# A change to a kernel

A Trainium2 kernel in raw Bass. Each change is traced through the code before it is run; then its result is given, and at the end why.

## The inputs

From the reference program:

~~~python
D_MODEL = 1024
BATCH = 1
SEQ = 1024
DEPTH = 1
CHUNK = 64
Q_BLOCK = 128
MEM_LEN = 256
NORM_EPS = 1e-6
MIX_WIDTH = D_MODEL
MLA_WIDTH = MIX_WIDTH // 2
RWKV_WIDTH = MIX_WIDTH - MLA_WIDTH
MLA_HEADS = 8
MLA_V_DIM = MLA_WIDTH // MLA_HEADS
MLA_NOPE_DIM = MLA_V_DIM
MLA_ROPE_DIM = MLA_NOPE_DIM // 2
MLA_Q_RANK = 3 * D_MODEL // 16
MLA_KV_RANK = D_MODEL // 8
ROPE_THETA = 10000.0
RWKV_HEAD = 64
RWKV_HEADS = RWKV_WIDTH // RWKV_HEAD
DECAY_RANK = 32
ICL_RANK = 32
GATE_RANK = 96
VRES_RANK = 32
GN_EPS = 64e-5
CA_HEADS = 4
CA_HEAD_DIM = D_MODEL // CA_HEADS
D_FF = 4 * D_MODEL
MLA_COLS = MLA_Q_RANK + MLA_KV_RANK + MLA_ROPE_DIM
RWKV_COLS0 = 3 * RWKV_WIDTH + DECAY_RANK + ICL_RANK + GATE_RANK
RWKV_COLS = RWKV_COLS0 + VRES_RANK
IN_COLS0 = MLA_COLS + RWKV_COLS0
IN_COLS = MLA_COLS + RWKV_COLS
kernel_name = "hybrid_mla_rwkv7_stream_encoder"
~~~

The reference program's inputs, by name, type and shape:

~~~text
x: float32 [1, 1024, 1024]
mem: float32 [1, 256, 1024]
positions: int32 [1, 1024]
mix_norm: float32 [1, 1024]
w_in_first: float32 [1024, 2048]
w_in_rest: float32 [0, 1024, 2080]
shift_mu_first: float32 [1696]
shift_mu_rest: float32 [0, 1728]
mla_q_norm: float32 [1, 192]
mla_w_uq: float32 [1, 192, 768]
mla_kv_norm: float32 [1, 128]
mla_w_ukv: float32 [1, 128, 1024]
mla_out_norm: float32 [1, 512]
rwkv_w0: float32 [1, 512]
rwkv_w2: float32 [1, 32, 512]
rwkv_a0: float32 [1, 512]
rwkv_a2: float32 [1, 32, 512]
rwkv_g2: float32 [1, 96, 512]
rwkv_v0: float32 [0, 512]
rwkv_v2: float32 [0, 32, 512]
rwkv_k_k: float32 [1, 512]
rwkv_k_a: float32 [1, 512]
rwkv_r_k: float32 [1, 8, 64]
rwkv_ln_w: float32 [1, 512]
rwkv_ln_b: float32 [1, 512]
w_out: float32 [1, 1024, 1024]
ca_norm: float32 [1, 1024]
mem_norm: float32 [1024]
ca_wq: float32 [1, 1024, 1024]
ca_wkv: float32 [1, 1024, 2048]
ca_wo: float32 [1, 1024, 1024]
mlp_norm: float32 [1, 1024]
mlp_w_up: float32 [1, 1024, 4096]
mlp_w_down: float32 [1, 4096, 1024]
final_norm: float32 [1024]
~~~

## The kernel

This version passes the check below. Parts that the changes do not touch are left out, as marked.

~~~python
from contextlib import ExitStack
import math
import numpy as np
import concourse.bass as bass
from concourse import mybir
F32 = mybir.dt.float32
F32R = mybir.dt.float32r
I32 = mybir.dt.int32
ACT = mybir.ActivationFunctionType
ALU = mybir.AluOpType
AX_X = mybir.AxisListType.X
P = 128
D = 1024
S = 1024
KT = D // P
NW = S // P
HALF = 512
MEM = 256
CH = 64
# ... lines 20 to 36 left out
V_MIX, V_CA, V_MLP, V_FIN, V_MEM, V_MU = 0, 8, 16, 24, 32, 40
V_QN, V_KVN, V_ON = 56, 58, 59
V_W0, V_A0, V_KK, V_KA, V_RK, V_LW, V_LB = 63, 67, 71, 75, 79, 83, 87
NV = 91
# ... lines 41 to 44 left out
U_IN, U_OUT, U_MK, U_MV, U_Q, U_O, U_MLP = 0, 16, 24, 32, 40, 48, 56
# ... lines 46 to 65 left out
    half = ROPE // 2
# ... lines 67 to 88 left out
def fill_plan():
    plan, left, u, half, owed = {}, 24, FILL, 1, 0
    for h in range(MLA_HEADS):
        for slot in range(len(QUOTA)):
# ... lines 93 to 96 left out
            end = None
            if u < U_OUT and left == 0:
                end = (u, half)
# ... lines 100 to 102 left out
FILLS, UNFILLED = fill_plan()
class Steps:
    def __init__(self, semaphore, names):
        self.sem, self.names, self.n = semaphore, names, len(names)
# ... lines 107 to 115 left out
def build(nc, x_t, mem_t, pos, wall, vecs, con_d, headw, wv_d, lora_d, out_t):
    with ExitStack() as ctx:
# ... lines 118 to 127 left out
        def sem(name):
            return ctx.enter_context(nc.semaphore(name))
        xn, sa = overlay(("xn", [P, KT, 2, S], F32R), ("sa", [P, 16384], F32))
        proj, hid, sbx, memr = overlay(("proj", [P, 16, S], F32), ("hid", [P, KT, 2, S], F32R),
                                       ("sbx", [P, 16384], F32), ("memr", [P, 16384], F32R))
        H = sb("H", [P, KT, S])
        wraw, sc_w = overlay(("wraw", [P, 2, KT * P], F32), ("sc_w", [P, 2048], F32))
        wsp, sc_s = overlay(("wsp", [P, 2, KT, 2, P], F32R), ("sc_s", [P, 4096], F32))
        con = sb("con", [P, NCON])
        vec = sb("vec", [P, NV])
        omu = sb("omu", [P, 16])
# ... lines 139 to 141 left out
        step = sb("step", [P, S])
        tmp = sb("tmp", [P, 2, S])
        ssum = sb("ssum", [P, S])
# ... lines 145 to 149 left out
        PS = ctx.enter_context(nc.psum_tensor("PS", [P, 8, HALF], F32))
        def two(b):
            return PS[:, b:b + 2, :].rearrange("p a n -> p (a n)")
        def win(w):
            return slice(P * w, P * w + P)
        hs_ = H[:, :, :].rearrange("p k t -> p (k t)")
# ... lines 156 to 168 left out
        headw_sb = ssum[:, 0:640]
        wv_sb = ssum[:, 640:768]
        o_places = [hs_[:, 7168:8192], proj[:, T_K, :], proj[:, T_K + 1, :], o_stage[:, :]]
        o_dram = nc.dram_tensor("o_dram", (PAIRS, P, S), F32, kind="Internal").ap()
        def place(n):
            return sa[:, 1024 * n:1024 * n + 1024]
        def rows4(ap):
            return [ap[:, HALF * k:HALF * k + HALF].rearrange("p (w n) -> p w n", w=4) for k in range(2)]
        rAR = [sa[:, 2048 * n:2048 * n + 2048].rearrange("p (w a t) -> p w a t", w=NW, a=2) for n in range(2)]
# ... lines 178 to 183 stand in the diff
        rAL = [rows4(hs_[:, 0:1024]) + rows4(place(15)), rows4(hs_[:, 1024:2048]) + rows4(hs_[:, 2048:3072])]
        rXX = [hs_[:, 3072 + 512 * w:3584 + 512 * w].rearrange("p (a h n) -> p a h n", a=2, h=2)
               for w in range(NW)]
# ... lines 187 to 221 left out
        con_loaded, vec_loaded = sem("con_loaded"), sem("vec_loaded")
        x_loaded = [sem(f"x_loaded{k}") for k in range(KT)]
        raw_loaded = [sem("raw_loaded0"), sem("raw_loaded1")]
# ... lines 225 to 229 left out
        half_ready, half_free = sem("half_ready"), sem("half_free")
        o_stored, o_loaded = sem("o_stored"), sem("o_loaded")
        mask_made, step_made = sem("mask_made"), sem("step_made")
        stored = sem("stored")
        vec_made = sem("vec_made")
        w_split = sem("w_split")
        w_head = sem("w_head")
# ... lines 237 to 243 stand in the diff
            sem("nsum_ready"), sem("var_ready"), sem("std_ready"), sem("rstd_ready"), sem("nb_ready"))
        scaled = sem("scaled")
        head_ready = sem("head_ready")
        xn_ready = sem("xn_ready")
# ... lines 248 to 255 stand in the diff
        MP_DVE = Steps(sem("mla_pre_dve"), ["posf", "ang", "turns", "m1", "r1", "m2", "r2", "clamp", "abs",
                                            "one", "csc", "css", "var1", "var", "rstd", "kr1", "kr2", "kr",
                                            "cq0", "cq1", "ckv"])
# ... lines 259 to 353 left out
        def _(sp):
            def weights(u0, n):
                with sp.Fori(0, n // 2) as i:
                    for k in range(2):
                        if U_MK + 2 <= u0 <= U_Q + 1:
                            sp.wait_ge(mem_split, 2 * i + (u0 - U_MK - 1 + k))
                        else:
# ... lines 361 to 371 stand in the diff
            def head_weights(p):
                if p == 0:
                    sp.wait_ge(nsum_ready, 1)
                else:
# ... lines 376 to 389 stand in the diff
            head_weights(1)
            for u in range(11, 15):
                weight(u)
            head_weights(2)
            store_o(0)
            weight(15)
            store_o(1)
            head_weights(3)
            def lora_first(n):
                if n >= 1:
                    sp.wait_ge(P_PE.sem, P_PE.at(f"la1_{n - 1}", -1))
                else:
                    sp.wait_ge(acc_ready, U_OUT + 2)
# ... lines 403 to 444 left out
            sp.wait_ge(xn_ready, KT + PAIRS)
            for kt in range(KT):
                sp.dma_start(H[:, kt, :], x_t[kt]).then_inc(x_loaded[kt], 16)
# ... lines 448 to 450 left out
            for kt in range(KT):
                sp.wait_ge(out_scaled, kt + 1)
                sp.dma_start(out_t[kt], proj[:, kt, :]).then_inc(stored, 16)
            sp.wait_ge(stored, 16 * KT)
        @block.gpsimd
        def _(pool):
            def split_weights(u0, n):
                with pool.Fori(0, n // 2) as i:
                    for k in range(2):
                        raw = wraw[:, k, :].rearrange("p (k n) -> p k n", k=KT)
                        pool.wait_ge(raw_loaded[k], 16 * (i + (u0 // 2 + 1)))
                        pool.wait_ge(acc_ready, 2 * i + (u0 + k + 1))
                        nc.gpsimd.sem_inc(pool_turn, 1)
                        nc.gpsimd.tensor_copy(wsp[:, k, :, 0, :], raw).then_inc(w_head, 1)
                        pool.wait_ge(w_head, 2 * i + (by_pool(u0) + k + 1))
                        nc.gpsimd.tensor_tensor(wsp[:, k, :, 1, :], raw, wsp[:, k, :, 0, :].bitcast(F32),
# ... lines 467 to 475 stand in the diff
                if p >= 1:
                    pool.wait_ge(o_stored, 16 * p)
                o_all = mO[p % 2].rearrange("p w n -> p (w n)")
# ... lines 479 to 482 left out
            def prep(n, s):
                i = n % 2
                wt = rW.rearrange("p (c t) -> p c t", c=NC)[:, :, CH - 1:CH].broadcast_to([P, NC, CH])
# ... lines 486 to 492 left out
                if s == 13:
                    pool.wait_ge(P_DVE.sem, P_DVE.at(f"kt_{n}", -1))
                    nc.gpsimd.tensor_tensor(rKh[i].rearrange("p (c t) -> p c t", c=NC),
                                            proj[:, T_K + n, :].rearrange("p (c t) -> p c t", c=NC), wt,
# ... lines 497 to 501 left out
                                            ALU.mult).then_inc(P_POOL.sem, P_POOL.one(f"bh_{n}"))
            for p in range(PAIRS):
                pair_norm(p)
# ... lines 505 to 510 stand in the diff
                for g in range(NW // 2):
                    for k in range(2):
                        w, i = 2 * g + k, k
# ... lines 514 to 531 left out
            pool.wait_ge(acc_free, U_Q + 4)
            pool.wait_ge(xn_ready, 3 * KT)
            with pool.Fori(0, CA_HEADS // 2) as i:
                for a in range(2):
                    if a == 1:
                        pool.wait_ge(acc_free, U_O + 2)
                    pool.wait_ge(C_PE.sem, C_PE.at(f"o{2 * a + 1}", i - 1))
                    nc.gpsimd.sem_inc(pool_turn, 1)
                    for k in range(2):
                        nc.gpsimd.tensor_copy(cQh[a][:, k, :], cQ[:, bass.ds(4 * i + (2 * a + k), 1), :].rearrange(
                            "p a t -> p (a t)")).then_inc(ca_stage, 1)
                    for k in range(2):
                        nc.gpsimd.tensor_copy(cVh[a][:, k, :], cV[:, k, bass.ds(512 * i + 256 * a, 256)]).then_inc(
                            ca_stage, 1)
            split_weights(U_O, UNITS - U_O)
        @block.tensor
        def _(pe):
            nc.tensor.sem_inc(acc_ready, 2)
            nc.tensor.sem_inc(C_PE.sem, C_PE.n)
            def gemm(u0, n, src, ready):
# ... lines 552 to 586 stand in the diff
                    pe.wait_ge(half_free, u - 4)
                elif half == 1:
                    pe.wait_ge(acc_free, u + 2)
                elif u < FILL:
                    pe.wait_ge(acc_free, u + 2)
                else:
                    pe.wait_ge(half_free, u - 3)
                for kt in range(KT):
                    for a, b in ((0, 0), (0, 1), (1, 0)):
                        last = nc.tensor.matmul(PS[:, bank, :], wsp[:, u % 2, kt, a, :],
                                                xn[:, kt, b, HALF * half:HALF * half + HALF],
                                                start=(kt == 0 and (a, b) == (0, 0)), stop=(kt == KT - 1 and a == 1))
                        if kt == KT - 1 and a == 1:
                            last.then_inc(acc_ready if half == 0 else half_ready, 1)
# ... lines 601 to 617 left out
            pe.wait_ge(acc_free, 4 + 2)
# ... lines 619 to 995 left out
            with pe.Fori(0, 4) as i:
                for k in range(2):
                    pe.wait_ge(mem_split, 2 * i + (k + 1))
                    pe.wait_ge(acc_free, 2 * i + (U_MK + k + 1))
# ... lines 1000 to 1004 left out
                    last.then_inc(acc_ready, 1)
# ... lines 1006 to 1011 left out
            for u in range(8):
                pe.wait_ge(mem_split, 8 + u + 1)
                pe.wait_ge(acc_free, U_MV + u + 1)
# ... lines 1015 to 1018 left out
                last.then_inc(acc_ready, 1)
# ... lines 1020 to 1023 left out
            pe.wait_ge(acc_free, U_O + 2)
# ... lines 1025 to 1065 left out
                    cturn(g)
                    if g in (2, 4, 6):
                        cvalues(g // 2 - 1)
                cvalues(3)
# ... lines 1070 to 1084 stand in the diff
            nc.scalar.sem_inc(C_ACT.sem, C_ACT.n)
            def square(i, src):
                nc.scalar.activation(tmp[:, i % 2, :], src, ACT.Square).then_inc(sq_ready, 1)
            def norm(n):
                act.wait_ge(var_ready, n + 1)
                nc.scalar.activation(small[:, 8:16], small[:, 0:8], ACT.Sqrt).then_inc(std_ready, 1)
            def heads(n):
# ... lines 1092 to 1104 stand in the diff
            nc.scalar.activation(mCos, mT[1], ACT.Sin, bias=con[:, C_PI2:C_PI2 + 1], scale=-1.0).then_inc(
                MP_ACT.sem, MP_ACT.one("cos"))
            act.wait_ge(acc_free, T_CQ + 3)
            nc.scalar.activation(mQ, proj[:, T_CQ, :], ACT.Square).then_inc(MP_ACT.sem, MP_ACT.one("sq1"))
            act.wait_ge(acc_free, T_CQWA + 3)
            nc.scalar.activation(mK[0:HD], proj[0:HD, T_CQWA, :], ACT.Square).then_inc(MP_ACT.sem, MP_ACT.one("sq2"))
            act.wait_ge(acc_free, T_CKV + 3)
            nc.scalar.activation(mP[0], proj[:, T_CKV, :], ACT.Square).then_inc(MP_ACT.sem, MP_ACT.one("sq3"))
            act.wait_ge(MP_DVE.sem, MP_DVE.at("var", -1))
            nc.scalar.activation(small[:, 16:32], small[:, 0:16], ACT.Sqrt).then_inc(MP_ACT.sem, MP_ACT.one("std"))
            nc.scalar.activation(proj[64:96, T_CQWA, :], proj[64:96, T_CQWA, :], ACT.Tanh).then_inc(rp_act, 1)
            act.wait_ge(acc_free, T_GK + 3)
            nc.scalar.activation(proj[0:96, T_GK, :], proj[0:96, T_GK, :], ACT.Tanh, scale=0.5).then_inc(rp_act, 1)
            act.wait_ge(MP_DVE.sem, MP_DVE.at("kr", -1))
            def m_at(st, name):
                act.wait_ge(st.sem, st.at(name, -1))
            def keys(h):
                m_at(M_PE, f"kp{h}")
                nc.scalar.copy(mK[0:HD], two(2)[0:HD]).then_inc(M_ACT.sem, M_ACT.one(f"k{h}"))
            def values(p):
                m_at(M_PE, f"vp{p}")
                nc.scalar.copy(mV.rearrange("p w n -> p (w n)"), two(4)).then_inc(M_ACT.sem, M_ACT.one(f"v{p}"))
# ... lines 1127 to 1136 left out
            def turned(h, q):
# ... lines 1138 to 1142 left out
                nc.scalar.copy(mPT[q % 2][:, 0:P * (q + 1)], two(4)[:, 0:P * (q + 1)]).then_inc(
# ... lines 1144 to 1149 left out
            def prep(n, s):
# ... lines 1151 to 1153 left out
                if s in (2, 3):
# ... lines 1155 to 1157 left out
                    nc.scalar.activation(rT1[:, halves(s - 2)], PS[:, 7, :], ACT.Tanh, bias=vech[:, n:n + 1],
                                         scale=0.5).then_inc(sem_, one(f"tw{s - 2}"))
                if s in (4, 5):
                    r_at(P_PE, f"la{s - 4}_{n}")
                    nc.scalar.activation(rA[:, halves(s - 4)], PS[:, 7, :], ACT.Tanh, bias=vech[:, 4 + n:5 + n],
                                         scale=0.5).then_inc(sem_, one(f"ta{s - 4}"))
# ... lines 1164 to 1173 left out
                if s == 7:
                    r_at(P_ACT, f"kl1_{n}")
                    nc.scalar.activation(rB[i], rB[i], ACT.Exp, scale=-0.5).then_inc(sem_, one("kf"))
                if s == 8:
# ... lines 1178 to 1181 left out
                    nc.scalar.activation(rW, rWi, ACT.Exp, scale=-half_e).then_inc(sem_, one("W"))
                if s == 9:
                    r_at(P_ACT, f"W_{n}")
                    nc.scalar.activation(rWi, rWi, ACT.Exp, scale=half_e).then_inc(sem_, one("Wi"))
                if s == 9:
# ... lines 1187 to 1189 left out
                    nc.scalar.copy(rWT[i][:, :, 0], wt[0:HD]).then_inc(sem_, one("wt0"))
# ... lines 1191 to 1249 left out
            for p in range(PAIRS):
                for g in range(NW // 2):
# ... lines 1252 to 1255 left out
                    for w in ab:
                        r_at(L_PE, f"pg{p}_{w}")
                        nc.scalar.copy(rPG[w % 2].rearrange("p h n -> p (h n)"), PS[:, 2 + 2 * (w % 2), 0:256]).then_inc(
                            L_ACT.sem, L_ACT.one(f"pg{p}_{w}"))
                    beside(p, t + 4)
                    for w in ab:
                        r_at(L_PE, f"ry{p}_{w}")
                        nc.scalar.copy(rRY[w % 2].rearrange("p h n -> p (h n)"), PS[:, 3 + 2 * (w % 2), 0:256]).then_inc(
# ... lines 1264 to 1266 left out
                    for k in range(4):
                        if k % 2:
                            w = ab[k // 2]
                            r_at(L_PE, f"y{p}_{2 * w + 1}")
                            nc.scalar.copy(proj[:, T_R + p, win(w)], PS[:, 3 + 2 * (w % 2), 0:P]).then_inc(
# ... lines 1272 to 1281 left out
            for kt in range(KT):
                r_at(O_DVE, f"out1_{PAIRS - 1}")
                nc.scalar.copy(xn[:, kt, 0, :], mixed(kt)).then_inc(head_ready, 1)
            act.wait_ge(mem_loaded, 16)
            nc.scalar.activation(cMt, cMem, ACT.Square).then_inc(mm_act, 1)
            def residual_squares(u0, n):
                with act.Fori(0, 4) as i:
                    for k in range(2):
                        act.wait_ge(h_added, 2 * i + (u0 + k + 1))
                        act.wait_ge(sq_added, 2 * i + (KT * n + k - 1))
                        square(k, H[:, bass.ds(2 * i + k, 1), :].rearrange("p a t -> p (a t)"))
            act.wait_ge(mm_dve, 9)
            nc.scalar.activation(small[:, 34:36], small[:, 32:34], ACT.Sqrt).then_inc(mm_act, 1)
            for kt in range(KT):
                act.wait_ge(mm_dve, 10 + kt + 1)
                nc.scalar.copy(memn[:, kt, 0, :], cMt[:, kt, :]).then_inc(mm_act, 1)
            def value_columns(u):
                act.wait_ge(acc_ready, U_MV + u + 3)
                nc.scalar.copy(cVT[u % 2], PS[:, 2 * (u % 2), 0:MEM]).then_inc(vt_copied, 1)
            def value_rows(u):
                act.wait_ge(vt_turned, u + 1)
                nc.scalar.copy(cV[:, :, win(u)], PS[:, 2 * (u % 2) + 1, 0:MEM].rearrange(
                    "p (t n) -> p t n", t=2)).then_inc(acc_free, 1)
            residual_squares(0, 1)
            with act.Fori(0, 4) as i:
                for k in range(2):
                    act.wait_ge(acc_ready, 2 * i + (U_MK + k + 3))
                    nc.scalar.copy(cK[:, bass.ds(2 * i + k, 1), :].rearrange("p a t -> p (a t)"),
                                   PS[:, 2 * k, 0:MEM]).then_inc(acc_free, 1)
            norm(1)
            for kt in range(KT):
                act.wait_ge(scaled, KT + kt + 1)
                nc.scalar.copy(xn[:, kt, 0, :], tmp[:, kt % 2, :]).then_inc(head_ready, 1)
                act.wait_ge(raw_loaded[kt % 2], 16 * ((U_MV + kt) // 2 + 1))
                act.wait_ge(acc_ready, U_MV + kt + 1)
                nc.scalar.copy(wsp[:, kt % 2, :, 0, :], wraw[:, kt % 2, :].rearrange(
                    "p (k n) -> p k n", k=KT)).then_inc(mem_head, 1)
                if kt >= 1:
# ... lines 1320 to 1325 left out
            with act.Fori(0, 4) as i:
                for k in range(2):
                    act.wait_ge(acc_ready, 2 * i + (U_Q + k + 3))
                    nc.scalar.copy(cQ[:, bass.ds(2 * i + k, 1), :].rearrange("p a t -> p (a t)"),
                                   two(2 * k)).then_inc(acc_free, 1)
            with act.Fori(0, CA_HEADS // 2) as i:
# ... lines 1332 to 1336 left out
                for g in range(8):
# ... lines 1338 to 1342 left out
                    for w in range(2):
                        c = 2 * g + w
                        e = nc.scalar.activation(cP[g % 2][:, w, :], PS[:, 4 + g % 2, MEM * w:MEM * w + MEM], ACT.Exp,
                                                 bias=cBias[:, c:c + 1], scale=CA_SCALE, accum_out=cSum[:, c:c + 1])
                    e.then_inc(C_ACT.sem, C_ACT.one(f"e{g}"))
# ... lines 1348 to 1368 stand in the diff
        def _(dve):
            nc.vector.sem_inc(acc_free, 2)
            nc.vector.sem_inc(hid_ready, 2)
            nc.vector.sem_inc(C_DVE.sem, C_DVE.n)
            def norm(n):
                dve.wait_ge(nsum_ready, n + 1)
                nc.vector.tensor_scalar(small[:, 0:8], PS[:, 4, 0:NW], 1.0 / D, EPS, ALU.mult, ALU.add).then_inc(
                    var_ready, 1)
                dve.wait_ge(std_ready, n + 1)
                nc.vector.reciprocal(small[:, 16:24], small[:, 8:16]).then_inc(rstd_ready, 1)
            def scale_and_split(n, pas, gain, between=lambda kt: None):
                def rest(kt):
                    dve.wait_ge(head_ready, KT * pas + kt + 1)
                    nc.vector.tensor_tensor(xn[:, kt, 1, :], tmp[:, kt % 2, :], xn[:, kt, 0, :].bitcast(F32),
                                            ALU.subtract).then_inc(xn_ready, 1)
                dve.wait_ge(nb_ready, n + 1)
                for kt in range(KT):
# ... lines 1386 to 1409 stand in the diff
            def after(name):
                dve.wait_ge(MP_DVE.sem, MP_DVE.at(name, -1))
# ... lines 1412 to 1438 stand in the diff
            after("posf")
            mp(nc.vector.tensor_scalar(mT[0], mT[0], con[:, C_INV:C_INV + 1], None, ALU.mult), "ang")
            after("ang")
            mp(nc.vector.tensor_scalar(mT[1], mT[0], 1.0 / (2 * math.pi), MAGIC, ALU.mult, ALU.add), "turns")
            first_unit(1)
            after("turns")
            mp(nc.vector.tensor_scalar(mCos, mT[1], -MAGIC, -6.28125, ALU.add, ALU.mult), "m1")
            after("m1")
            mp(nc.vector.tensor_tensor(mT[0], mT[0], mCos, ALU.add), "r1")
            mp(nc.vector.tensor_scalar(mT[1], mT[1], -MAGIC, -(2 * math.pi - 6.28125), ALU.add, ALU.mult), "m2")
            after("m2")
# ... lines 1450 to 1453 left out
            after("clamp")
# ... lines 1455 to 1461 left out
            dve.wait_ge(MP_PE.sem, MP_PE.at("sums", -1))
            mp(nc.vector.tensor_scalar(small[:, 0:8], PS[:, 4, 0:8], 1.0 / QR, EPS, ALU.mult, ALU.add), "var1")
            mp(nc.vector.tensor_scalar(small[:, 8:16], PS[:, 4, 8:16], 1.0 / KVR, EPS, ALU.mult, ALU.add), "var")
# ... lines 1465 to 1470 stand in the diff
            after("kr2")
            mp(nc.vector.tensor_tensor(mK[HD:P], mT[0][HD:P], mT[1][HD:P], ALU.add), "kr")
            dve.wait_ge(MP_PE.sem, MP_PE.at("bq", -1))
            mp(nc.vector.scalar_tensor_tensor(proj[:, T_CQ, :], proj[:, T_CQ, :], vec[:, V_QN:V_QN + 1], two(4),
# ... lines 1475 to 1480 stand in the diff
                                              ALU.mult, ALU.mult), "ckv")
            dve.wait_ge(rp_act, 2)
            nc.vector.tensor_scalar(proj[0:96, T_GK, :], proj[0:96, T_GK, :], 0.5, 0.5, ALU.mult, ALU.add).then_inc(
# ... lines 1484 to 1521 left out
            def filled(h, slot):
                end = FILLS[h, slot][1]
# ... lines 1524 to 1529 left out
            def prep(n, s):
# ... lines 1531 to 1543 left out
                if s == 5:
                    own("t1p")
                    if n == 0:
                        dve.wait_ge(step_made, 2)
# ... lines 1548 to 1563 left out
                    r(nc.vector.tensor_tensor(kk_, rT1, rWi, ALU.mult), "kt")
# ... lines 1565 to 1752 left out
            for kt in range(1, KT):
                dve.wait_ge(mm_dve, kt)
                nc.vector.tensor_tensor(cMs, cMs, cMt[:, kt, :], ALU.add).then_inc(mm_dve, 1)
            def residual(u0, j0, n):
                nc.vector.memset(ssum[:, :], 0.0).then_inc(ssum_zero, 1)
                dve.wait_ge(ssum_zero, n)
                with dve.Fori(0, 4) as i:
                    for k in range(2):
                        tile = H[:, bass.ds(2 * i + k, 1), :].rearrange("p a t -> p (a t)")
                        dve.wait_ge(acc_ready, 2 * i + (u0 + k + 3))
                        nc.vector.tensor_tensor(tile, two(2 * k), tile, ALU.add).then_inc(h_added, 1)
                        dve.wait_ge(h_added, 2 * i + (j0 + k + 1))
                        nc.vector.sem_inc(acc_free, 1)
                        dve.wait_ge(sq_ready, 2 * i + (KT * n + k + 1))
                        dve.wait_ge(sq_added, 2 * i + (KT * n + k))
                        nc.vector.tensor_tensor(ssum[:, :], ssum[:, :], tmp[:, k, :], ALU.add).then_inc(sq_added, 1)
            dve.wait_ge(mm_pe, 1)
            nc.vector.tensor_scalar(small[:, 32:34], PS[:, 4, 0:2], 1.0 / D, EPS, ALU.mult, ALU.add).then_inc(mm_dve, 1)
# ... lines 1771 to 1776 left out
            for kt in range(KT):
                dve.wait_ge(mm_act, 2 + kt + 1)
                nc.vector.tensor_tensor(memn[:, kt, 1, :], cMt[:, kt, :], memn[:, kt, 0, :].bitcast(F32),
                                        ALU.subtract).then_inc(mm_dve, 1)
            for kt in range(KT):
                dve.wait_ge(x_loaded[kt], 32)
            residual(U_OUT, 0, 1)
            with dve.Fori(0, 4) as i:
                for k in range(2):
                    raw = wraw[:, k, :].rearrange("p (k n) -> p k n", k=KT)
                    dve.wait_ge(raw_loaded[k], 16 * (i + (U_MK // 2 + 1)))
                    dve.wait_ge(acc_ready, 2 * i + (U_MK + k + 1))
                    nc.vector.tensor_copy(wsp[:, k, :, 0, :], raw).then_inc(mem_head, 1)
                    dve.wait_ge(mem_head, 2 * i + (k + 1))
                    nc.vector.tensor_tensor(wsp[:, k, :, 1, :], raw, wsp[:, k, :, 0, :].bitcast(F32),
                                            ALU.subtract).then_inc(mem_split, 1)
            def value_weights(kt):
                raw = wraw[:, kt % 2, :].rearrange("p (k n) -> p k n", k=KT)
                dve.wait_ge(mem_head, 8 + kt + 1)
                nc.vector.tensor_tensor(wsp[:, kt % 2, :, 1, :], raw, wsp[:, kt % 2, :, 0, :].bitcast(F32),
                                        ALU.subtract).then_inc(mem_split, 1)
            norm(1)
            scale_and_split(1, 2, V_CA, value_weights)
            with dve.Fori(0, CA_HEADS // 2) as i:
# ... lines 1801 to 1823 left out
                def crest(o):
                    dve.wait_ge(C_ACT.sem, C_ACT.at(f"h{o}", i))
                    half = HALF * (o % 2)
                    dst = xn[:, bass.ds(4 * i + 2 * (o // 2), 2), :, half:half + HALF]
                    c(nc.vector.tensor_tensor(dst[:, :, 1, :], PS[:, 2 * (o % 2):2 * (o % 2) + 2, :],
                                              dst[:, :, 0, :].bitcast(F32), ALU.subtract), f"l{o}")
# ... lines 1830 to 1835 left out
                        copy_cpt(g - 1)
                    if g in (4, 6):
                        crest(g // 2 - 2)
# ... lines 1839 to 1862 stand in the diff
                        dve.wait_ge(acc_ready, 16 * c + 2 * i + (U_MLP + 8 + k + 3))
# ... lines 1864 to 1875 stand in the diff
def tiles(w, rows):
    k, n = w.shape
    return w.reshape(k // P, P, n // P, P).transpose(2, 1, 0, 3).reshape(n // P, P, k)
def layout(x, mem, positions, mix_norm, w_in_first, w_in_rest, shift_mu_first, shift_mu_rest,
# ... lines 1880 to 1893 left out
    up, down = np.asarray(mlp_w_up)[0], np.asarray(mlp_w_down)[0]
# ... lines 1895 to 1898 left out
    vecs = np.zeros((P, NV), f32)
# ... lines 1900 to 1941 left out
~~~

## The check

Each version is built for the chip and then run in the instruction-level simulator with its race detector on. The run must end, and the outputs must be finite and agree with the reference within bounds. A version can fail by a data race, a semaphore race, a deadlock, NaN or inf, wrong values, a read of memory that it has not written, or a refusal by the build. The simulator fills memory that was never written with NaN and refuses most reads of bytes that still belong to an earlier tile. The race detector takes semaphore waits and drains, with what follows from them, as order. Queue order serves between TensorE's matmuls and transposes, except in the row-tile case below; on another engine it does not order a compute instruction's write after an earlier compute instruction's read, whatever the distance. It also counts as data races, when nothing orders them, two engines on one PSUM bank and 32-partition quadrant, reads included; two matmuls from different row tiles of one tiling mode into one bank and quadrant; and two Pool instructions in which different Q7 cores both read or both write the same 16 partitions, the cores being counted from each operand's start partition. A wait on an engine's compute instruction covers its earlier compute instructions. Most reads of SBUF or PSUM bytes last written under another tensor's name are refused, padding included.

## Change 1, to the kernel above

~~~diff
--- before.py
+++ after.py
@@ -178,6 +178,7 @@
         rB, rBh, rKh = ([place(b + n) for n in range(2)] for b in (4, 6, 8))
         rT1, rW, rWi, rA, rKK = (place(n) for n in range(10, 15))
         rStep = step[:, :]
+        rbc, zt = step[:, :], tmp[:, 1, :]
         rBV = [proj[:, t, :] for t in (T_CQ, T_CKV, T_V, T_V + 1)]
         rSq = mO_odd[:, :]
         rWT = [rsm[:, 32 * n:32 * n + 32].rearrange("p (c h) -> p c h", h=2) for n in range(2)]
@@ -237,7 +238,7 @@
         mem_head, mem_split = sem("mem_head"), sem("mem_split")
         acc_ready = sem("acc_ready")
         acc_free = sem("acc_free")
-        proj_part = sem("proj_part")
+        proj_part, z_made, factor_made = sem("proj_part"), sem("z_made"), sem("factor_made")
         sq_ready = sem("sq_ready")
         sq_added = sem("sq_added")
         nsum_ready, var_ready, std_ready, rstd_ready, nb_ready = (
@@ -248,8 +249,8 @@
         h_added = sem("h_added")
         ssum_zero = sem("ssum_zero")
         pool_turn = sem("pool_turn")
-        relu_ready, hsq_ready, hhead_ready, hid_ready = (
-            sem("relu_ready"), sem("hsq_ready"), sem("hhead_ready"), sem("hid_ready"))
+        relu_ready, relu_scaled, hsq_ready, hhead_ready, hid_ready = (
+            sem("relu_ready"), sem("relu_scaled"), sem("hsq_ready"), sem("hhead_ready"), sem("hid_ready"))
         ca_hi, ca_lo = sem("ca_hi"), sem("ca_lo")
         out_scaled = sem("out_scaled")
         MP_ACT = Steps(sem("mla_pre_act"), ["sin", "cos", "sq1", "sq2", "sq3", "std"])
@@ -361,11 +362,17 @@
                             sp.wait_ge(w_split, 2 * i + (by_pool(u0) + k + 1))
                         sp.dma_start(wraw[:, k, :], wall[bass.ds(2 * i + (u0 + k), 1)].rearrange(
                             "a p n -> (a p) n")).then_inc(raw_loaded[k], 16)
+            def weight(u):
+                sp.wait_ge(w_split, u + 1)
+                sp.dma_start(wraw[:, u % 2, :], wall[u]).then_inc(raw_loaded[u % 2], 16)
+            sp.dma_start(vec[:, :], vecs).then_inc(vec_loaded, 16)
+            weight(0)
             for kt in range(KT):
                 sp.dma_start(H[:, kt, :], x_t[kt]).then_inc(x_loaded[kt], 16)
-            sp.dma_start(vec[:, :], vecs).then_inc(vec_loaded, 16)
+            weight(1)
             sp.dma_start(con[:, :], con_d).then_inc(con_loaded, 16)
-            weights(U_IN, 4)
+            weight(2)
+            weight(3)
             sp.wait_ge(zeros_made, 1)
             for k in (1, 2):
                 sp.dma_start(matrices[k], zeros).then_inc(zeros_stored, 16)
@@ -376,14 +383,11 @@
                     sp.wait_ge(M_PE.sem, M_PE.at(f"kp{2 * p - 1}", -1))
                 sp.dma_start(headw_sb, headw[p]).then_inc(headw_loaded, 16)
                 sp.dma_start(wv_sb, wv_d[:, P * p:P * p + P]).then_inc(wv_loaded, 16)
-            def weight(u):
-                sp.wait_ge(w_split, u + 1)
-                sp.dma_start(wraw[:, u % 2, :], wall[u]).then_inc(raw_loaded[u % 2], 16)
             def store_o(p):
                 sp.wait_ge(M_DVE.sem, M_DVE.at(f"ot{p}_1", -1))
                 sp.dma_start(o_dram[p], o_stage[:, :]).then_inc(o_stored, 16)
             head_weights(0)
-            sp.wait_ge(xn_ready, KT)
+            sp.wait_ge(sq_added, KT)
             sp.dma_start(posi, pos.broadcast_to([P, S])).then_inc(pos_loaded, 16)
             for u in range(4, 11):
                 weight(u)
@@ -467,9 +471,6 @@
                                                 ALU.subtract).then_inc(w_split, 1)
             nc.gpsimd.sem_inc(w_split, 2)
             nc.gpsimd.memset(zeros, 0.0).then_inc(zeros_made, 1)
-            nc.gpsimd.memset(step[:, :], 1.0).then_inc(step_made, 1)
-            pool.wait_ge(step_made, 1)
-            nc.gpsimd.memset(step[:, 0:S:CH], 0.0).then_inc(step_made, 1)
             split_weights(U_IN, 10)
             def pair_norm(p):
                 pool.wait_ge(M_DVE.sem, M_DVE.at(f"o{2 * p + 1}_7", -1))
@@ -505,6 +506,10 @@
                 if p < len(SPLITS):
                     split_weights(*SPLITS[p])
                 if p == PAIRS - 2:
+                    pool.wait_ge(acc_free, U_OUT + 2)
+                    nc.gpsimd.memset(step[:, :], 1.0).then_inc(step_made, 1)
+                    pool.wait_ge(step_made, 1)
+                    nc.gpsimd.memset(step[:, 0:S:CH], 0.0).then_inc(step_made, 1)
                     for s in range(SLOTS):
                         prep(0, s)
             for p in range(PAIRS):
@@ -552,35 +557,47 @@
                 with pe.Fori(0, n // 2) as i:
                     for k in range(2):
                         unit(2 * i + (u0 + k), k, src, ready, u0 >= U_Q)
-            def unit(u, k, src, ready, after_memory=True):
+            def unit(u, k, src, ready, after_memory=True, bank=None, middle=lambda: None):
                 pe.wait_ge(w_split, u + (3 - MEM_UNITS if after_memory else 3))
-                pe.wait_ge(acc_free, u + 1)
+                if bank is None:
+                    bank = 2 * k
+                    pe.wait_ge(acc_free, u + 1)
                 for kt in range(KT):
                     ready(kt)
+                    if kt == KT // 2:
+                        middle()
                     for a, b in ((0, 0), (0, 1), (1, 0)):
                         for half in range(2):
                             last = nc.tensor.matmul(
-                                PS[:, 2 * k + half, :], wsp[:, k, kt, a, :],
+                                PS[:, bank + half, :], wsp[:, k, kt, a, :],
                                 src[:, kt, b, HALF * half:HALF * half + HALF],
                                 start=(kt == 0 and (a, b) == (0, 0)), stop=(kt == KT - 1 and a == 1))
                 last.then_inc(acc_ready, 1)
-            def norm(n):
+            def norm_sum(n):
                 pe.wait_ge(sq_added, KT * (n + 1))
                 for w in range(NW):
                     last = nc.tensor.matmul(PS[:, 4, w:w + 1], ssum[:, win(w)], con[:, C_ONE:C_ONE + 1],
                                             start=True, stop=True)
                 last.then_inc(nsum_ready, 1)
+            def norm_spread(n):
                 pe.wait_ge(rstd_ready, n + 1)
                 for w in range(NW):
-                    last = nc.tensor.matmul(PS[:, 5 + w // 4, P * (w % 4):P * (w % 4) + P],
+                    last = nc.tensor.matmul(PS[:, 4 + w // 4, P * (w % 4):P * (w % 4) + P],
                                             small[:, 16 + w:17 + w].broadcast_to([P, P]), ident,
                                             start=True, stop=True)
                 last.then_inc(nb_ready, 1)
+            def norm(n):
+                norm_sum(n)
+                norm_spread(n)
             def split_ready(n):
                 return lambda kt: pe.wait_ge(xn_ready, KT * n + kt + 1)
+            unit(0, 0, xn, split_ready(0), False, 0)
+            unit(1, 1, xn, split_ready(0), False, 2)
             pe.wait_ge(con_loaded, 16)
-            norm(0)
-            gemm(U_IN, 4, xn, split_ready(0))
+            norm_sum(0)
+            unit(2, 0, xn, split_ready(0), False, 6, lambda: norm_spread(0))
+            pe.wait_ge(acc_free, 3)
+            unit(3, 1, xn, split_ready(0), False, 0)
             def g_half(u, half, bank):
                 pe.wait_ge(w_split, u + 3)
                 if u < FILL and half == 1 and u > 4:
@@ -1070,15 +1087,26 @@
             def ca_ready(kt):
                 pe.wait_ge(C_DVE.sem, C_DVE.at("l3", 1))
             gemm(U_O, 8, xn, ca_ready)
-            norm(2)
-            with pe.Fori(0, 4) as c:
+            def up(c, i, k):
+                unit(16 * c + 2 * i + (U_MLP + k), k, hid, split_ready(3))
+            def down(c):
                 with pe.Fori(0, 4) as i:
                     for k in range(2):
-                        unit(16 * c + 2 * i + (U_MLP + k), k, xn, split_ready(3))
+                        unit(16 * c + 2 * i + (U_MLP + 8 + k), k, xn,
+                             lambda kt: pe.wait_ge(hid_ready, 8 * c + kt + 3))
+            up(0, 0, 0)
+            norm_sum(2)
+            up(0, 0, 1)
+            norm_spread(2)
+            with pe.Fori(1, 4) as i:
+                for k in range(2):
+                    up(0, i, k)
+            down(0)
+            with pe.Fori(1, 4) as c:
                 with pe.Fori(0, 4) as i:
                     for k in range(2):
-                        unit(16 * c + 2 * i + (U_MLP + 8 + k), k, hid,
-                             lambda kt: pe.wait_ge(hid_ready, 8 * c + kt + 3))
+                        up(c, i, k)
+                down(c)
             norm(3)
         @block.scalar
         def _(act):
@@ -1092,13 +1120,22 @@
                 for kt in range(KT):
                     act.wait_ge(scaled, KT * n + kt + 1)
                     nc.scalar.copy(xn[:, kt, 0, :], tmp[:, kt % 2, :]).then_inc(head_ready, 1)
-            for kt in range(KT):
-                act.wait_ge(x_loaded[kt], 16)
+            def gained(dst, kt, gain):
+                nc.scalar.activation(dst[:, kt, 0, :], H[:, kt, :], ACT.Copy, scale=vec[:, gain + kt:gain + kt + 1]).then_inc(
+                    head_ready, 1)
+            def first_square(kt):
                 if kt >= 2:
                     act.wait_ge(sq_added, kt - 1)
                 square(kt, H[:, kt, :])
+            act.wait_ge(vec_loaded, 16)
+            for kt in range(KT):
+                act.wait_ge(x_loaded[kt], 16)
+                gained(xn, kt, V_MIX)
+                if kt % 2:
+                    first_square(kt // 2)
+            for kt in range(KT // 2, KT):
+                first_square(kt)
             norm(0)
-            heads(0)
             act.wait_ge(MP_DVE.sem, MP_DVE.at("clamp", -1))
             nc.scalar.activation(mSin, mT[0], ACT.Sin).then_inc(MP_ACT.sem, MP_ACT.one("sin"))
             act.wait_ge(MP_DVE.sem, MP_DVE.at("abs", -1))
@@ -1348,21 +1385,35 @@
                     if g in (3, 5, 7):
                         cheads(g // 2 - 1)
                 cheads(3)
-            residual_squares(8, 2)
+            for kt in range(KT):
+                act.wait_ge(h_added, KT + kt + 1)
+                gained(hid, kt, V_MLP)
+                act.wait_ge(sq_added, 2 * KT + kt - 1)
+                square(kt % 2, H[:, kt, :])
+            def hidden(c, i, k):
+                n = 8 * c + 2 * i
+                act.wait_ge(acc_ready, 16 * c + 2 * i + (U_MLP + k + 3))
+                act.wait_ge(hid_ready, n + (k + 1))
+                nc.scalar.activation(tmp[:, k, :], two(2 * k), ACT.Relu).then_inc(relu_ready, 1)
+            def hidden_head(c, i, k):
+                act.wait_ge(hsq_ready, 8 * c + 2 * i + (k + 1))
+                nc.scalar.copy(xn[:, bass.ds(2 * i + k, 1), 0, :].rearrange("p a t -> p (a t)"),
+                               tmp[:, k, :]).then_inc(hhead_ready, 1)
+            act.wait_ge(sq_added, 3 * KT)
+            hidden(0, 0, 0)
             norm(2)
-            heads(2)
-            def hidden(c):
+            hidden(0, 0, 1)
+            for k in range(2):
+                hidden_head(0, 0, k)
+            with act.Fori(1, 4) as i:
+                for k in range(2):
+                    hidden(0, i, k)
+                    hidden_head(0, i, k)
+            with act.Fori(1, 4) as c:
                 with act.Fori(0, 4) as i:
                     for k in range(2):
-                        n = 8 * c + 2 * i
-                        act.wait_ge(acc_ready, 16 * c + 2 * i + (U_MLP + k + 3))
-                        act.wait_ge(hid_ready, n + (k + 1))
-                        nc.scalar.activation(tmp[:, k, :], two(2 * k), ACT.Relu).then_inc(relu_ready, 1)
-                        act.wait_ge(hsq_ready, n + (k + 1))
-                        nc.scalar.copy(hid[:, bass.ds(2 * i + k, 1), 0, :].rearrange("p a t -> p (a t)"),
-                                       tmp[:, k, :]).then_inc(hhead_ready, 1)
-            with act.Fori(0, 4) as c:
-                hidden(c)
+                        hidden(c, i, k)
+                        hidden_head(c, i, k)
             residual_squares(40, 3)
             norm(3)
         @block.vector
@@ -1386,24 +1437,37 @@
                     if kt >= 2:
                         dve.wait_ge(xn_ready, KT * pas + kt - 1)
                     nc.vector.scalar_tensor_tensor(tmp[:, kt % 2, :], H[:, kt, :], vec[:, gain + kt:gain + kt + 1],
-                                                   two(5), ALU.mult, ALU.mult).then_inc(scaled, 1)
+                                                   two(4), ALU.mult, ALU.mult).then_inc(scaled, 1)
                     if kt >= 1:
                         rest(kt - 1)
                     between(kt)
                 rest(KT - 1)
-            for kt in range(KT):
+            def gained_rest(dst, kt, gain, done):
+                dve.wait_ge(head_ready, done + 1)
+                nc.vector.scalar_tensor_tensor(dst[:, kt, 1, :], H[:, kt, :], vec[:, gain + kt:gain + kt + 1],
+                                               dst[:, kt, 0, :].bitcast(F32), ALU.mult, ALU.subtract).then_inc(xn_ready, 1)
+            def first_sum(kt):
                 dve.wait_ge(sq_ready, kt + 1)
                 if kt == 0:
                     nc.vector.tensor_copy(ssum[:, :], tmp[:, 0, :]).then_inc(sq_added, 1)
                 else:
                     dve.wait_ge(sq_added, kt)
                     nc.vector.tensor_tensor(ssum[:, :], ssum[:, :], tmp[:, kt % 2, :], ALU.add).then_inc(sq_added, 1)
+            def spread_factor(n, dst):
+                dve.wait_ge(nb_ready, n + 1)
+                nc.vector.tensor_copy(dst, two(4)).then_inc(factor_made, 1)
             dve.wait_ge(vec_loaded, 16)
+            for kt in range(KT):
+                gained_rest(xn, kt, V_MIX, kt)
+                if kt % 2:
+                    first_sum(kt // 2)
+            for kt in range(KT // 2, KT):
+                first_sum(kt)
             nc.vector.tensor_scalar(omu[:, :], vec[:, V_MU:V_MU + 16], -1.0, 1.0, ALU.mult, ALU.add).then_inc(vec_made, 1)
             nc.vector.tensor_scalar(vech[:, 0:8], vec[:, V_W0:V_W0 + 8], 0.5, None, ALU.mult).then_inc(vec_made, 1)
             nc.vector.tensor_scalar(vech[:, 8:12], vec[:, V_KA:V_KA + 4], 0.5, None, ALU.mult).then_inc(vec_made, 1)
             norm(0)
-            scale_and_split(0, 0, V_MIX)
+            spread_factor(0, rbc)
             dve.wait_ge(vec_made, 3)
             def mp(ins, name):
                 ins.then_inc(MP_DVE.sem, MP_DVE.one(name))
@@ -1412,27 +1476,29 @@
             dve.wait_ge(con_loaded, 16)
             nc.vector.tensor_copy(mask_row[:, 0:P], con[0:1, C_RA:C_RA + P]).then_inc(mask_made, 1)
             nc.vector.tensor_copy(mask_row[:, P:2 * P], con[0:1, C_RB:C_RB + P]).then_inc(mask_made, 1)
-            def evict(u, first, n, src, ready, count, freed, parts):
+            def evict(u, first, n, src, z, ready, count, freed, parts):
                 t = PROJ_TILE[u]
                 end = first + n
                 dve.wait_ge(ready, count)
-                nc.vector.tensor_scalar(proj[:, t, first:end], src[:, 0:n], omu[:, t:t + 1], None,
-                                        ALU.mult).then_inc(proj_part, 1)
+                nc.vector.tensor_tensor(z, src, rbc[:, first:end], ALU.mult).then_inc(z_made, 1)
+                dve.wait_ge(z_made, parts)
+                nc.vector.tensor_scalar(proj[:, t, first:end], z, omu[:, t:t + 1], None, ALU.mult).then_inc(proj_part, 1)
                 dve.wait_ge(proj_part, parts)
                 m = min(n, S - 1 - first)
-                nc.vector.scalar_tensor_tensor(proj[:, t, first + 1:first + 1 + m], src[:, 0:m], vec[:, V_MU + t:V_MU + t + 1],
+                nc.vector.scalar_tensor_tensor(proj[:, t, first + 1:first + 1 + m], z[:, 0:m], vec[:, V_MU + t:V_MU + t + 1],
                                                proj[:, t, first + 1:first + 1 + m], ALU.mult, ALU.add).then_inc(freed, 1)
             def evict_half(u, half):
                 bank = 7 if u >= FILL or half == 0 else 6
                 if u == 9 and half == 1:
                     dve.wait_ge(zeros_stored, 32)
                 if half == 1:
-                    evict(u, HALF, HALF, PS[:, bank, :], half_ready, u - 3, half_free, 2 * u - 3)
+                    evict(u, HALF, HALF, PS[:, bank, :], zt[:, HALF:S], half_ready, u - 3, half_free, 2 * u - 3)
                 else:
                     dve.wait_ge(half_free, u - 3)
-                    evict(u, 0, HALF, PS[:, bank, :], acc_ready, u + 3, acc_free, 2 * u - 2)
+                    evict(u, 0, HALF, PS[:, bank, :], zt[:, 0:HALF], acc_ready, u + 3, acc_free, 2 * u - 2)
             def first_unit(u):
-                evict(u, 0, S, two(2 * (u % 2)), acc_ready, u + 3, acc_free, u + 1)
+                evict(u, 0, S, two((0, 2, 6, 0)[u]), hs_[:, 0:1024], acc_ready, u + 3, acc_free, u + 1)
+            dve.wait_ge(factor_made, 1)
             first_unit(0)
             dve.wait_ge(pos_loaded, 16)
             mp(nc.vector.tensor_copy(mT[0], posi), "posf")
@@ -1465,6 +1531,7 @@
             dve.wait_ge(MP_ACT.sem, MP_ACT.at("std", -1))
             mp(nc.vector.reciprocal(small[:, 32:48], small[:, 16:32]), "rstd")
             evict_half(4, 1)
+            dve.wait_ge(half_free, 1)
             dve.wait_ge(MP_PE.sem, MP_PE.at("e12", -1))
             mp(nc.vector.tensor_tensor(mT[0][HD:P], two(0)[HD:P], mCos[HD:P], ALU.mult), "kr1")
             mp(nc.vector.tensor_tensor(mT[1][HD:P], two(2)[HD:P], mSin[HD:P], ALU.mult), "kr2")
@@ -1475,6 +1542,7 @@
                                               ALU.mult, ALU.mult), "cq0")
             mp(nc.vector.scalar_tensor_tensor(proj[0:HD, T_CQWA, :], proj[0:HD, T_CQWA, :],
                                               vec[0:HD, V_QN + 1:V_QN + 2], two(4)[0:HD], ALU.mult, ALU.mult), "cq1")
+            after("kr")
             evict_half(4, 0)
             dve.wait_ge(MP_PE.sem, MP_PE.at("bkv", -1))
             mp(nc.vector.scalar_tensor_tensor(proj[:, T_CKV, :], proj[:, T_CKV, :], vec[:, V_KVN:V_KVN + 1], two(0),
@@ -1839,24 +1907,37 @@
                 copy_cpt(7)
                 crest(2)
                 crest(3)
-            residual(U_O, 8, 2)
-            norm(2)
-            scale_and_split(2, 3, V_MLP)
-            def hidden(c):
-                with dve.Fori(0, 4) as i:
-                    for k in range(2):
-                        n = 8 * c + 2 * i
-                        dve.wait_ge(relu_ready, n + (k + 1))
-                        nc.vector.tensor_tensor(tmp[:, k, :], tmp[:, k, :], tmp[:, k, :], ALU.mult).then_inc(
-                            hsq_ready, 1)
-                        nc.vector.sem_inc(acc_free, 1)
-                        dve.wait_ge(hhead_ready, n + (k + 1))
-                        dve.wait_ge(hsq_ready, n + (k + 1))
-                        dst = hid[:, bass.ds(2 * i + k, 1), :, :].rearrange("p a b t -> p (a b) t")
-                        nc.vector.tensor_tensor(dst[:, 1, :], tmp[:, k, :], dst[:, 0, :].bitcast(F32),
-                                                ALU.subtract).then_inc(hid_ready, 1)
-            with dve.Fori(0, 3) as c:
-                hidden(c)
+            nc.vector.memset(ssum[:, :], 0.0).then_inc(ssum_zero, 1)
+            dve.wait_ge(ssum_zero, 2)
+            with dve.Fori(0, 4) as i:
+                for k in range(2):
+                    j = 2 * i + k
+                    tile = H[:, bass.ds(j, 1), :].rearrange("p a t -> p (a t)")
+                    dve.wait_ge(acc_ready, 2 * i + (U_O + k + 3))
+                    nc.vector.tensor_tensor(tile, two(2 * k), tile, ALU.add).then_inc(h_added, 1)
+                    dve.wait_ge(h_added, 2 * i + (8 + k + 1))
+                    nc.vector.sem_inc(acc_free, 1)
+                    both = hid[:, bass.ds(j, 1), :, :].rearrange("p a b t -> p (a b) t")
+                    dve.wait_ge(head_ready, 2 * i + (3 * KT + k + 1))
+                    nc.vector.scalar_tensor_tensor(both[:, 1, :], tile, vec[:, bass.ds(j + V_MLP, 1)],
+                                                   both[:, 0, :].bitcast(F32), ALU.mult, ALU.subtract).then_inc(xn_ready, 1)
+                    dve.wait_ge(sq_ready, 2 * i + (2 * KT + k + 1))
+                    dve.wait_ge(sq_added, 2 * i + (2 * KT + k))
+                    nc.vector.tensor_tensor(ssum[:, :], ssum[:, :], tmp[:, k, :], ALU.add).then_inc(sq_added, 1)
+            def hidden(c, i, k, first=False):
+                n = 8 * c + 2 * i
+                if not first:
+                    dve.wait_ge(relu_ready, n + (k + 1))
+                    nc.vector.sem_inc(acc_free, 1)
+                nc.vector.tensor_tensor(tmp[:, k, :], tmp[:, k, :], ssum[:, :], ALU.mult).then_inc(relu_scaled, 1)
+                dve.wait_ge(relu_scaled, n + (k + 1))
+                nc.vector.tensor_tensor(tmp[:, k, :], tmp[:, k, :], tmp[:, k, :], ALU.mult).then_inc(hsq_ready, 1)
+                dve.wait_ge(hhead_ready, n + (k + 1))
+                dve.wait_ge(hsq_ready, n + (k + 1))
+                dst = xn[:, bass.ds(2 * i + k, 1), :, :].rearrange("p a b t -> p (a b) t")
+                nc.vector.tensor_tensor(dst[:, 1, :], tmp[:, k, :], dst[:, 0, :].bitcast(F32),
+                                        ALU.subtract).then_inc(hid_ready, 1)
+            def downs(c):
                 with dve.Fori(0, 4) as i:
                     for k in range(2):
                         tile = H[:, bass.ds(2 * i + k, 1), :].rearrange("p a t -> p (a t)")
@@ -1864,12 +1945,29 @@
                         nc.vector.tensor_tensor(tile, two(2 * k), tile, ALU.add).then_inc(h_added, 1)
                         dve.wait_ge(h_added, 8 * c + 2 * i + (16 + k + 1))
                         nc.vector.sem_inc(acc_free, 1)
-            hidden(3)
+            def hiddens(c, i0):
+                with dve.Fori(i0, 4) as i:
+                    for k in range(2):
+                        hidden(c, i, k)
+            norm(2)
+            for k in range(2):
+                dve.wait_ge(relu_ready, k + 1)
+                nc.vector.sem_inc(acc_free, 1)
+            spread_factor(2, ssum[:, :])
+            dve.wait_ge(factor_made, 2)
+            for k in range(2):
+                hidden(0, 0, k, True)
+            hiddens(0, 1)
+            downs(0)
+            with dve.Fori(1, 3) as c:
+                hiddens(c, 0)
+                downs(c)
+            hiddens(3, 0)
             residual(UNITS - 8, 40, 3)
             norm(3)
             dve.wait_ge(nb_ready, 4)
             for kt in range(KT):
-                nc.vector.scalar_tensor_tensor(proj[:, kt, :], H[:, kt, :], vec[:, V_FIN + kt:V_FIN + kt + 1], two(5),
+                nc.vector.scalar_tensor_tensor(proj[:, kt, :], H[:, kt, :], vec[:, V_FIN + kt:V_FIN + kt + 1], two(4),
                                                ALU.mult, ALU.mult).then_inc(out_scaled, 1)
         for st in STEPS:
             assert st.next > 0 and st.next % st.n == 0, st.names
~~~

### Trace

1. The hunks, in order.
 - New views: `rbc` on `step`, `zt` on `tmp[:, 1, :]`.
 - New semaphores: `z_made`, `factor_made`, `relu_scaled`.
 - SP: `vec` and weights 0 to 3 are loaded around x; `posi` now waits `sq_added`.
 - Pool: the `step` memsets move to pair PAIRS - 2, behind `acc_free` U_OUT + 2.
 - PE: `unit` takes a bank and a middle hook; `norm` is split; the spread moves from banks 5-6 to 4-5; units 0 to 3 use banks 0, 2, 6, 0.
 - PE, MLP: up projections read `hid`, down projections read `xn`, and norm 2 sits inside them.
 - ACT: `gained` writes xn/hid heads; `heads(0)` and `heads(2)` are gone; `hidden` is split.
 - DVE: `gained_rest`, `first_sum` and `spread_factor` replace `scale_and_split(0, 0, V_MIX)`; `evict` multiplies by `rbc` first; waits `half_free` 1 and `after("kr")` are added; the MLP section replaces `scale_and_split(2, 3, V_MLP)`; the final scale reads `two(4)`.

2. Front start-up: can SP, Pool, PE and ACT get going? `w_split` starts at 2 from Pool, so `weight(0)` (needs 1) and `weight(1)` (needs 2) issue at once. Pool needs `acc_ready` 1 and 2 for units 0 and 1, and PE gave 2. Pool then makes `w_split` 3 and 4, which release `weight(2)` and `weight(3)`. Unit 0 on PE waits `w_split` 3. `vec` is loaded before ACT's `gained` needs it. Start-up closes.

3. ACT and DVE over the first norm. ACT at kt=5 runs `first_square(2)`, which waits `sq_added` 1. DVE reaches `first_sum(0)` after `gained_rest(1)`, needing `head_ready` 2 and `sq_ready` 1, both given by ACT at kt=1. The last, `first_square(7)`, waits `sq_added` 6, given after `sq_ready` 6. No cycle here.

4. PE: unit 2 calls `norm_spread(0)` at kt=4, which waits `rstd_ready` 1. That needs `nsum_ready` 1, issued before unit 2, then DVE `var_ready`, ACT `std_ready`. Unit 2 uses banks 6-7, the spread 4-5, so groups do not share a bank. Unit 3 takes banks 0-1 after `acc_free` 3 (2 initial plus `first_unit(0)`). The spread overwrites bank 4 only after DVE's `var_ready` read, ordered through `std_ready` and `rstd_ready`. This closes.

5. `evict` for the first units writes z to `hs_[:, 0:1024]`, which is H tile 0. Its readers were ACT's gained and square and DVE's `gained_rest`; `sq_added` 8 lies behind all of them through norm 0. The name is the same tensor H. `z_made` counts: unit u waits `parts` = u + 1, and `first_unit` 0 to 3 make 1 to 4. Unit 4's half 1 waits 2*4 - 3 = 5 and half 0 waits 6. The counts agree.

6. Which counters lose increments with the removed blocks? `scale_and_split(0, 0, V_MIX)` used to add 8 to `scaled`, 8 to `xn_ready`, and let ACT's `heads(0)` add 8 to `head_ready`. `gained` and `gained_rest` restore `head_ready` and `xn_ready` to 8. `scaled`, however, is incremented on the printed lines only inside `scale_and_split`, by `.then_inc(scaled, 1)`.

7. Who waits on `scaled` now? `heads(n)` keeps its wait, but its calls for 0 and 2 are removed. The cross-attention block on ACT is not in the diff: `act.wait_ge(scaled, KT + kt + 1)`, followed by the copy into `xn[:, kt, 0, :]`. With KT = 8 the first trip asks for 9, a middle trip (kt=3) for 12, the last for 16.

8. What value can `scaled` reach there? Before the change it was 8 from pass 0, and `scale_and_split(1, 2, V_CA, value_weights)` took it from 9 to 16, matching exactly. After the change this is the only remaining call. Its kt=0 trip makes `scaled` 1. Could the call run to 8 and still be enough? No: even 8 is below 9.

9. Following it by hand. DVE at kt=0 issues the scale into `tmp[:, 0, :]` (`scaled` = 1), skips `rest`, then runs `value_weights(0)`, which waits `mem_head` 8 + 0 + 1 = 9. The eight earlier `mem_head` come from DVE's own loop over U_MK. The ninth is ACT's `.then_inc(mem_head, 1)`, which stands after the `scaled` wait of 9. ACT waits for DVE and DVE waits for ACT. The PE unit loop over U_MV waits `mem_split` 9, so it stops as well. Lines left out could hold another increment of `scaled`, but unchanged ones adding 8 would have made the old wait pass before pass 1 wrote `tmp`; the old exact count speaks against it.

10. The remaining places: MLP. `head_ready` reaches 24 before `hid`, and DVE waits 3*KT + k + 1 = 25. `xn_ready` 25 to 32 meets `split_ready(3)`. `hid_ready` starts at 2 and `down` waits 8c + kt + 3. Overwriting `xn` in chunk c + 1 follows `acc_ready` of an up unit behind `down(c)` on PE; the Trainium skill's tensor engine page states that matmuls complete in program order. ReLU commutes with the positive factor in `ssum`. Nothing fails here, but the stream does not arrive.

11. Does anything earlier fail with certainty? The moved `step` memset follows `acc_free` U_OUT + 2, so the first-half evictions that read `rbc` are done, and the second halves on DVE come before the last first halves by `half_free`. The place of `posi` is on a left-out line. The printed lines show no certain earlier fault. The forecast is a stop in the cross-attention norm: `scaled` stays at 1 against a wait for 9, on every schedule.

Verdict before the run: it deadlocks (chance of passing: 3 in 100).

### Result

The version deadlocked.

~~~text
DeadlockException: Deadlock detected!
simulate(): machine quiescent with 18 timeline(s) still parked — deadlock:
  core 0 I-10164: parked on SemWait { wait: SyncWait { sync_type: semaphore, id: 137, ant_name: Some("mem_head"), wait_mode: sem_ge_imm, wait_value: Some(9), wait_reg: None }, receive_overhead_ns: 7 }
  core 0 I-10913: parked on SemWait { wait: SyncWait { sync_type: semaphore, id: 138, ant_name: Some("mem_split"), wait_mode: sem_ge_reg, wait_value: None, wait_reg: Some("SP_tmp_337") }, receive_overhead_ns: 0 }
  core 0 I-10925: parked on SemWait { wait: SyncWait { sync_type: semaphore, id: 110, ant_name: Some("raw_loaded0"), wait_mode: sem_ge_reg, wait_value: None, wait_reg: Some("Pool_tmp_642") }, receive_overhead_ns: 8 }
[cut]
~~~

## Trying a fix

Step 9 found this fault: the park on `mem_head` 9 is `value_weights(0)` on DVE, held because ACT's printed wait asks `scaled` for KT + 0 + 1 = 9 while one call can give only 1 to 8. The `mem_split` and `raw_loaded0` parks follow; the message is cut. The wait must count from zero.

~~~diff
--- before.py
+++ after.py
@@ -1348,5 +1348,5 @@
             norm(1)
             for kt in range(KT):
-                act.wait_ge(scaled, KT + kt + 1)
+                act.wait_ge(scaled, kt + 1)
                 nc.scalar.copy(xn[:, kt, 0, :], tmp[:, kt % 2, :]).then_inc(head_ready, 1)
                 act.wait_ge(raw_loaded[kt % 2], 16 * ((U_MV + kt) // 2 + 1))
~~~

The remaining `scale_and_split` raises `scaled` to 1 through 8, so `kt + 1` waits for exactly the scale that fills `tmp[:, kt % 2, :]`. ACT can then give `mem_head` 9 to 16. `head_ready` 17 to 24 and `xn_ready` 17 to 24 still match. The risk is the reordered MLP, never reached by the first run: its printed counts and reuse waits close, but a hidden race or an overlay conflict on a left-out line could remain. Chance of passing: 84 in 100.

The patched version passed the check.

The pass confirms that the shifted wait was the only stop: cross-attention, the reordered MLP and the final norm all ran through in the simulator; the patched version was not run on a chip. The one-line patch cures the fault, adds no order and gives up nothing of the change. The uncalled helper `heads(n)` still waits `KT * n + kt + 1` on `scaled`; a new call of it would need the same recount.

## Why change 1 failed

A semaphore threshold must be reachable by the increments that the program still makes; the rule comes from the code. Before the change, pass 0 of `scale_and_split` gave the first 8 counts of `scaled`, so `KT + kt + 1` was exact. A chip would hang too: the Trainium skill's page on debugging hangs names unsatisfiable semaphore waits as a cause.

The trace in hindsight. The forecast was right. Steps 6 to 9 decided it: the lost increments, the stale threshold and the cycle between ACT and DVE.

Step 10 is thinly argued at its close: "ReLU commutes with the positive factor in `ssum`. Nothing fails here" was written without tracing the handovers of `tmp`, `ssum` and banks 4-5. The pass of the patched version settles that for the simulator only.

Steps 9 and 11 mention left-out lines. The deadlock removes the doubt about another increment of `scaled`, and the pass shows that `kt + 1` is reachable. The doubt of step 11, the place of `posi`, rests on a line that is not printed; the check of the patched version reported no fault there.

To carry over. When a change removes a call of a helper that increments a running semaphore, recount every wait on that semaphore in the blocks the diff leaves untouched, since thresholds there may still include the removed call's increments.
